# A change to a kernel

A Trainium2 kernel in raw Bass. Each change is traced through the code before it is run; then its result is given, and at the end why.

## The inputs

From the reference program:

~~~python
D_MODEL = 1024
BATCH = 1
SEQ = 256
DEPTH = 2
HEAD_DIM = 64
A_HEADS = 4
A_KV_HEADS = 2
A_GROUP = A_HEADS // A_KV_HEADS
A_WINDOW = 128
B_HEADS = 4
B_Q_RANK = 256
B_KV_RANK = 128
B_NOPE = 64
B_ROPE = 32
B_V = HEAD_DIM
ROPE_THETA = 10000.0
C_HEADS = 8
C_KV_HEADS = 2
C_GROUP = C_HEADS // C_KV_HEADS
C_CMP_BLOCK = 32
C_CMP_STRIDE = 16
C_CMP_HIDDEN = 128
C_SEL_BLOCK = 64
C_SEL_TOP = 16
C_WINDOW = 512
Q_BLOCK = 128
SEL_Q_BLOCK = 64
D_FF = 4096
N_EXPERTS = 8
TOP_K = 2
D_FF_EXPERT = 3584
NORM_EPS = 1e-6
NEG_INF = -1e30
A_Q_COLS = A_HEADS * HEAD_DIM
A_KV_COLS = A_KV_HEADS * HEAD_DIM
C_Q_COLS = C_HEADS * HEAD_DIM
C_KV_COLS = C_KV_HEADS * HEAD_DIM
C_GATE_COLS = C_HEADS * 3
IN_SPLITS = (A_Q_COLS, A_KV_COLS, A_KV_COLS, B_Q_RANK, B_KV_RANK, B_ROPE, C_Q_COLS,
             C_KV_COLS, C_KV_COLS, C_KV_COLS, C_KV_COLS, C_KV_COLS, C_KV_COLS, C_GATE_COLS)
N_IN = sum(IN_SPLITS)
MIX_WIDTH = A_HEADS * HEAD_DIM + B_HEADS * B_V + C_HEADS * HEAD_DIM
~~~

The reference program's inputs, by name, type and shape:

~~~text
x: float32 [1, 256, 1024]
positions: int32 [1, 256]
w_in: float32 [2, 1024, 2232]
a_sinks: float32 [2, 4]
g_cq: float32 [2, 256]
w_uq: float32 [2, 256, 384]
g_ckv: float32 [2, 128]
w_ukv: float32 [2, 128, 512]
c_w1_k: float32 [2, 32, 64, 128]
c_w2_k: float32 [2, 128, 64]
c_pe_k: float32 [2, 32, 64]
c_w1_v: float32 [2, 32, 64, 128]
c_w2_v: float32 [2, 128, 64]
c_pe_v: float32 [2, 32, 64]
g_oa: float32 [2, 256]
g_ob: float32 [2, 256]
g_oc: float32 [2, 512]
w_o: float32 [2, 1024, 1024]
g_pre_mix: float32 [2, 1024]
g_post_mix: float32 [2, 1024]
g_pre_ffn: float32 [2, 1024]
g_post_ffn: float32 [2, 1024]
ffn_w_gate: float32 [1, 1024, 4096]
ffn_w_up: float32 [1, 1024, 4096]
ffn_w_down: float32 [1, 4096, 1024]
moe_router: float32 [1, 1024, 8]
moe_w_gate: float32 [1, 8, 1024, 3584]
moe_w_up: float32 [1, 8, 1024, 3584]
moe_w_down: float32 [1, 8, 3584, 1024]
~~~

## The kernel

This version passes the check below. Parts that the changes do not touch are left out, as marked.

~~~python
from contextlib import ExitStack
import numpy as np
import concourse.bass as bass
from concourse import mybir
ALU = mybir.AluOpType
ACT = mybir.ActivationFunctionType
F32 = mybir.dt.float32
BF16 = mybir.dt.bfloat16
F32R = mybir.dt.float32r
I32 = mybir.dt.int32
AX_X = mybir.AxisListType.X
P = 128
D = 1024
S = 256
NT = S // P
DEPTH = 2
KD = D // P
EPS = 1e-6
HEAD = 64
A_HEADS, A_KV, A_WINDOW = 4, 2, 128
B_HEADS, B_QR, B_KVR, B_NOPE, B_ROPE = 4, 256, 128, 64, 32
C_HEADS, C_KV = 8, 2
CMP_BLOCK, CMP_STRIDE = 32, 16
N_CMP = (S - CMP_BLOCK) // CMP_STRIDE + 1
D_FF, D_FFE, N_EXP = 4096, 3584, 8
N_IN = 2232
QK_SCALE = HEAD ** -0.5
# ... lines 28 to 36 left out
PIECE = 2048
RING = 6
SPLITS = 3
FCH = 512
ECH = D_FFE // FCH
# ... lines 42 to 49 stand in the diff
MOE_AT = MIXER_AT[1] + N_MIXER
A_SLOPES = [2.0 ** (-8.0 * (i + 1) / A_HEADS) for i in range(A_HEADS)]
C_SLOPES = [2.0 ** (-8.0 * (i + 1) / C_HEADS) for i in range(C_HEADS)]
# ... lines 53 to 56 left out
CONSTS = [("ident", P), ("tri", P), ("iota", P), ("dist_a", SPAN), ("dist_c", SPAN), ("mask_b", SPAN),
          ("dist_cmp", NT * N_CMP), ("inv_freq", B_ROPE // 2), ("has_cmp", NT)]
# ... lines 59 to 64 left out
def constants():
# ... lines 66 to 68 left out
    cend = np.arange(N_CMP) * CMP_STRIDE + CMP_BLOCK - 1
# ... lines 70 to 84 left out
        self.sem, self.per_round = sem, per_round
    def at(self, rnd, k):
        return rnd * self.per_round + k
def decoder_kernel(nc, x_in, pos_in, consts_in, w, out):
    with ExitStack() as ctx:
        def sb(name, shape, dt=F32):
            return ctx.enter_context(nc.sbuf_tensor(name, shape, dt))
        def stage(name, per_round):
            return Stage(ctx.enter_context(nc.semaphore(name)), per_round)
        ps = ctx.enter_context(nc.psum_tensor("ps", [P, 8, 512], F32))
        def view(t, off, dims, p0=0, np_=P):
            pitch = 1
            for n in t.shape[1:]:
                pitch *= n
            return bass.AP(t, p0 * pitch + off, [[pitch, np_]] + [list(d) for d in dims])
        zone_at = -(-nc.sbuf_base // 32) * 32
        zone = sb("zone", [P, 16384])
        def split_view(name, off, dims):
            return nc.alloc_sbuf_tensor_at(name, [P] + dims, F32R, offset=zone_at + 4 * off)
        raw = sb("raw", [P, RING, PIECE])
# ... lines 105 to 111 left out
        w_uq = sb("w_uq", [P, 2, 384])
        w_ukv = sb("w_ukv", [P, 512])
        w2 = sb("w2", [P, 2, HEAD])
        pe_raw = sb("pe_raw", [16, 2, P])
        pe_t = sb("pe_t", [P, 2, 16])
# ... lines 117 to 120 left out
        g_cq = sb("g_cq", [P, DEPTH, 2])
        g_ckv = sb("g_ckv", [P, DEPTH])
# ... lines 123 to 130 left out
        kc_t = sb("kc_t", [P, 16])
        mean = sb("mean", [P, 8])
# ... lines 133 to 139 left out
        gate = sb("gate", [P, NT, 3 * C_HEADS])
# ... lines 141 to 159 left out
        HN, HT, FO = 0, 2048, 4096
        hn = zv(HN, NT, D)
# ... lines 162 to 170 left out
        Z = 6144
        aq_t = zv(Z, 2, S)
        akv = zv(Z + 512, 512)
# ... lines 174 to 176 left out
        KS, KW, XS, BL = Z + 2048, Z + 2560, Z + 3072, Z + 4096
        ksv = zv(KS, 512)
        kwv = zv(KW, 512)
        bl = zv(BL, NT, 416)
        CQN = BL + 832
        cqn_t = zv(CQN, 3, S)
        qn = zv(CQN + 768, NT, 256)
        kvb = zv(CQN + 1280, NT, 512)
        ROPE_IN = CQN + 2304
        ROPE_A, ROPE_B, ROPE_O = ROPE_IN + 320, ROPE_IN + 640, ROPE_IN + 960
        p_cmp = zv(ROPE_IN, 16, 32)
# ... lines 188 to 205 left out
        small_landed = stage("small_landed", 0)
# ... lines 207 to 230 left out
        proj_out_a = stage("proj_out_a", 7)
        proj_out_d = stage("proj_out_d", 6)
        lat_sq = stage("lat_sq", 4)
        lat_ready = stage("lat_ready", 1)
        lat_turned = stage("lat_turned", 2)
        latt_ready = stage("latt_ready", 2)
        latup_done = stage("latup_done", 4)
        latup_out = stage("latup_out", 4)
        kv_out = stage("kv_out", 2)
        qk_ready = stage("qk_ready", 1)
        qk_turned = stage("qk_turned", 3)
        qk_out = stage("qk_out", 3)
        pe_turned = stage("pe_turned", 1)
        blk_ready = stage("blk_ready", 2)
# ... lines 245 to 296 left out
        y_ready = stage("y_ready", 0)
        scattered = stage("scattered", 0)
        added = stage("added", 0)
# ... lines 300 to 305 stand in the diff
            def load(n, r, src, k):
                if n >= RING or not isinstance(r, int):
                    wait_piece(sp, lo_ready, n - RING, r)
                width = src.shape[-1]
# ... lines 310 to 316 stand in the diff
                     [:, HALF_F * i:HALF_F * (i + 1), :], HALF_F)
            def up_pieces(n, r, wt, ch):
                for half in range(2):
                    load(n + half, r, wt.rearrange("(p k) (c n) -> c p k n", k=KD, n=FCH)[ch]
# ... lines 321 to 325 left out
            def w1_load(layer):
                if layer:
                    sp.wait_ge(hid_done.sem, hid_done.at(layer - 1, 2))
                for i, name in enumerate(("c_w1_k", "c_w1_v")):
                    sp.dma_start(w1[:, i, :].rearrange("p (a e) -> p a e", e=P),
                                 w[name][layer].rearrange("(a b) d e -> (b d) a e", b=2)).then_inc(w1_landed.sem, 16)
            def aux_loads(layer):
                if layer:
                    sp.wait_ge(ckv_done.sem, ckv_done.at(layer - 1, 2))
                    sp.wait_ge(latup_done.sem, latup_done.at(layer - 1, 4))
                for dst, src in (
                    (w_uq[:, :, :], w["w_uq"][layer].rearrange("(p k) n -> p k n", k=2)),
                    (w_ukv[:, :], w["w_ukv"][layer]),
                    (w2[:, 0, :], w["c_w2_k"][layer]),
# ... lines 340 to 411 left out
        def _(pool):
            chain = [0]
            def to_rstd(a, n, stage_in, count, stage_out):
                pool.wait_ge(stage_in.sem, count)
                chain[0] += 1
                pool.tensor_scalar(var[:, a:a + n], mean[:, a:a + n], EPS, None, ALU.add).then_inc(pool_chain.sem, 1)
# ... lines 418 to 434 left out
        def _(pe):
            ident = c("ident")
# ... lines 437 to 440 left out
            def piece_view(n, off, dims):
                at = n % SPLITS * PIECE + off
                return view(w_hi, at, dims), view(w_lo, at, dims)
            def turn_h(b):
                for t in range(NT):
                    pe.wait_ge(hn_ready.sem, hn_ready.at(b, t + 1))
                    for half in range(2):
                        for k in range(4):
                            last = pe.transpose(ps[:, 2 * t + half, k * P:(k + 1) * P],
                                                view(zone, HN + t * D + 4 * half + k, [[KD, P]]), ident)
                        last.then_inc(hn_turned.sem, 1)
            def project(layer):
                def begin(i):
                    wait_piece(pe, lo_ready, MIXER_AT[layer] + i, 0)
# ... lines 455 to 461 stand in the diff
                                      k == 0, k == KD - 1)
                    return last
                def token_major(bank, col, i, a, n, t):
                    for k in range(KD):
                        last = passes(ps[:, bank, col:col + n],
                                      (h_hi[:, k, t * P:(t + 1) * P], h_lo[:, k, t * P:(t + 1) * P]),
                                      wcols(i, k, a, n), k == 0, k == KD - 1)
                    return last
                def keys_values(bank, i):
                    feature_major(bank, 0, i, 0)
                    for t in range(NT):
# ... lines 473 to 515 stand in the diff
                    for t in range(NT):
                        last = pe.transpose(ps[:, 3, k * S + t * P:k * S + (t + 1) * P],
# ... lines 518 to 535 stand in the diff
                    pe.wait_ge(blk_ready.sem, blk_ready.at(layer, i + 1))
                    for a in range(16):
                        last = pe.matmul(ps[:, 6, 32 * i:32 * i + 30],
# ... lines 539 to 544 stand in the diff
                        last = pe.transpose(ps[:, 3, pair * S + t * P:pair * S + (t + 1) * P],
                                            qn[:, t, pair * P:(pair + 1) * P], ident)
                last.then_inc(qk_turned.sem, 1)
# ... lines 548 to 554 stand in the diff
                    for t in range(NT):
                        last = pe.transpose(ps[:, 7, i * S + t * P:i * S + (t + 1) * P],
                                            zone[:, ROPE_O + i * S + t * P:ROPE_O + i * S + (t + 1) * P], ident)
# ... lines 558 to 573 stand in the diff
                        last = pe.matmul(ps[:, 6 + g, (t * 4 + j) * 16:(t * 4 + j) * 16 + N_CMP],
# ... lines 575 to 580 stand in the diff
                    n, r = slice(64 * half, 64 * half + 64), slice(32 * h, 32 * h + 32)
                    return ([(qn_t[n, pair, :], kn_t[n, pair, :]), (qkr_t[r, 0, :], qkr_t[r, 1, :])],
                            lambda t: kvb[:, t, 256 + h * HEAD:256 + (h + 1) * HEAD])
                g, j = divmod(h, 2 if kind == "A" else 4)
                q = aq_t if kind == "A" else cq_t
                kv = {"A": akv, "S": ksv, "W": kwv}[kind]
                n = slice(64 * g, 64 * g + 64)
                return ([(q[n, j, :], kv[n, 0:S])],
                        lambda t: kv[:, S + t * P + g * HEAD:S + t * P + (g + 1) * HEAD])
            def o_place(kind, h, t):
                if kind in "AB":
                    return ps[:, 4 + (kind == "B"), t * 256 + h * HEAD:t * 256 + (h + 1) * HEAD]
                return ps[:, (6 if kind == "S" else 4) + t, h * HEAD:(h + 1) * HEAD]
            def attention(layer):
                pe.wait_ge(cs_exp.sem, cs_exp.at(layer, 1))
                for t in range(NT):
                    for g in range(2):
                        last = pe.transpose(ps[:, 2, (2 * t + g) * P:(2 * t + g + 1) * P],
                                            view(zone, ROPE_IN + (t * 8 + 4 * g) * 32, [[1, P]]), ident)
# ... lines 600 to 779 left out
                expert(base + N_EXP - 1, True)
            pe.wait_ge(con_landed.sem, 16)
            pe.wait_ge(setup_done.sem, 2)
# ... lines 783 to 789 stand in the diff
                if layer % 2 == 0:
                    dense()
                else:
# ... lines 793 to 800 left out
        def _(act):
            for i, name in enumerate(("g_pre_mix", "g_pre_ffn")):
                act.dma_start(view(g_pre, i * KD, [[2 * KD, DEPTH], [1, KD]]),
                              w[name].rearrange("l (p k) -> p l k", k=KD)).then_inc(gpre_landed.sem, 16)
            act.dma_start(con[:, :], consts_in).then_inc(con_landed.sem, 16)
            def small(dst, src):
                act.dma_start(dst, src).then_inc(small_landed.sem, 16)
            for t in range(NT):
                small(pos_i[:, t:t + 1], pos_in[0, t * P:(t + 1) * P].rearrange("(p o) -> p o", o=1))
            for name, p0, n in (("g_oa", 0, 32), ("g_ob", 32, 32), ("g_oc", 64, 64)):
                small(g_out[p0:p0 + n, :, :], w[name].rearrange("l (p k) -> p l k", k=KD))
            small(g_cq[:, :, :], w["g_cq"].rearrange("l (p k) -> p l k", k=2))
            for layer in range(DEPTH):
                small(g_ckv[:, layer:layer + 1], w["g_ckv"][layer].rearrange("(p o) -> p o", o=1))
            small(sinks[:, :, :], bass.AP(w["a_sinks"].tensor, 0, [[0, P], [1, DEPTH * A_HEADS]]))
            small(router[:, :, :], w["moe_router"][0].rearrange("(p k) e -> p k e", k=KD))
            def square_mean(dst, src, junk, width):
                return act.activation(junk, src, ACT.Square, scale=float(width) ** -0.5, accum_out=dst)
            def split(n, r, words=PIECE):
                act.wait_ge(slot_landed[n % RING].sem, r * 16 + 16 * (n // RING + 1))
                if n >= SPLITS or not isinstance(r, int):
                    wait_piece(act, piece_used, n - SPLITS, r)
                act.activation(w_hi[:, n % SPLITS, 0:words], raw[:, n % RING, 0:words], ACT.Copy
# ... lines 824 to 830 stand in the diff
                    act.wait_ge(gained.sem, gained.at(b, i + 1))
                    act.activation(dst[:, 4 * half:4 * half + 4, t * P:(t + 1) * P],
                                   ps[:, i, :].rearrange("p (k n) -> p k n", k=4), ACT.Copy).then_inc(hi.sem, 1)
            def pre_norm(b):
                for t in range(NT):
                    if b == 0:
                        act.wait_ge(x_landed.sem, 16 * NT)
                    else:
                        act.wait_ge(x_updated.sem, x_updated.at(b - 1, t + 1))
                    square_mean(mean[:, t:t + 1], x[:, t, :], hn[:, t, :], D).then_inc(pre_sq.sem, 1)
            def post_norm(b, src):
                for t in range(NT):
                    square_mean(mean[:, t:t + 1], src(t), hn[:, t, :], D).then_inc(post_sq.sem, 1)
            def mixer(layer):
                def copied(i):
# ... lines 846 to 900 stand in the diff
                        act.wait_ge(max_ready.sem, max_ready.at(layer, j + 1))
                        act.activation(sc_sb[:, j % 5, 0:P], sc_sb[:, j % 5, 0:P], ACT.Exp, bias=nmax[:, j, 0:1],
                                       accum_out=rsum[:, j, 0:1])
                        act.activation(sc_sb[:, j % 5, P:SPAN], sc_sb[:, j % 5, P:SPAN], ACT.Exp, bias=nmax[:, j, 1:2],
                                       accum_out=rsum[:, j, 1:2]).then_inc(probs_ready.sem, 1)
                    if j == 5:
                        act.wait_ge(sink_arg.sem, sink_arg.at(layer, 1))
                        act.activation(sink_e[:, :, :], sink_e[:, :, :], ACT.Exp).then_inc(sink_exp.sem, 1)
                    i = j - 3
                    if i >= 0 and i < NJ and i % 2 == 0:
# ... lines 911 to 913 left out
                        act.activation(pt[:, 0, :], ps[:, 2, 0:SPAN], ACT.Copy).then_inc(pt_ready_a.sem, 1)
                    if j in (8, 12, 16):
                        split(w_o_at + (j - 8) // 4, 0)
                act.wait_ge(o_out.sem, o_out.at(layer, 4))
                for t in range(NT):
                    for g, (a, n) in enumerate(((0, 256), (256, 256), (512, 512))):
                        square_mean(mean[:, 3 * t + g:3 * t + g + 1], o_all[:, t, a:a + n], hn[:, t, a:a + n], n
# ... lines 921 to 932 left out
            def split_act(step, tiles):
                act.wait_ge(act_turned.sem, step)
                act.activation(act_hi[:, 0:tiles, :], ps[:, 2:2 + tiles, :], ACT.Copy).then_inc(acthi_ready.sem, 1)
# ... lines 936 to 945 left out
            for layer in range(DEPTH):
# ... lines 947 to 965 left out
                else:
                    act.wait_ge(route_arg.sem, 1)
                    act.activation(rt[:, 10, 0:2], rt[:, 9, 0:2], ACT.Exp).then_inc(route_exp.sem, 1)
# ... lines 969 to 974 left out
            def expert(e, last_one):
# ... lines 976 to 985 left out
                act.activation(y_sb, ps[:, 4:6, :], ACT.Copy).then_inc(y_ready.sem, 1)
# ... lines 987 to 1018 left out
        def _(dve):
            chain = [0]
            def link(ins):
                chain[0] += 1
                ins.then_inc(dve_chain.sem, 1)
                dve.wait_ge(dve_chain.sem, chain[0])
            def rest(n, r, words=PIECE):
                wait_piece(dve, hi_ready, n, r)
                dve.tensor_tensor(w_lo[:, n % SPLITS, 0:words], raw[:, n % RING, 0:words],
                                  w_hi[:, n % SPLITS, 0:words].bitcast(F32), ALU.subtract).then_inc(lo_ready.sem, 1)
# ... lines 1029 to 1045 left out
            def pre_norm(b, pieces):
                for t in range(NT):
                    dve.wait_ge(pre_rstd.sem, pre_rstd.at(b, t + 1))
                    dve.tensor_scalar(hn[:, t, :], x[:, t, :], rstd[:, t:t + 1], None, ALU.mult
                                      ).then_inc(hn_ready.sem, 1)
                for n, words in pieces:
                    rest(n, 0, words)
                rest_rows(hn_turned, h_gained, hhi_ready, h_ready, h_lo, h_hi, g_pre, b)
            def post_norm(b, src):
                dve.wait_ge(gpost_landed.sem, gpost_landed.at(b, 16))
                for t in range(NT):
                    dve.wait_ge(post_rstd.sem, post_rstd.at(b, t + 1))
                    hv = hn[:, t, :].rearrange("p (n c) -> p n c", n=2)
                    link(dve.scalar_tensor_tensor(out=hv, in0=src(t), scalar=rstd[:, t:t + 1],
                                                  in1=g_post[:, :].rearrange("p (n c) -> p n c", n=2),
                                                  op0=ALU.mult, op1=ALU.mult))
                    dve.tensor_tensor(x[:, t, :], x[:, t, :], hn[:, t, :], ALU.add).then_inc(x_updated.sem, 1)
            def mixer(layer):
# ... lines 1064 to 1104 stand in the diff
                        last = dve.tensor_tensor(view(zone, HN + i * 480 + g * 15, [[30, 16], [1, 15]]),
# ... lines 1106 to 1129 stand in the diff
                                    view(ps, bank * 512 + 64, [[96, 4], [1, 32]])).then_inc(latup_out.sem, 1)
                    link(dve.tensor_copy(view(zone, ROPE_IN + t * 160 + 128, [[1, 32]]), bl[:, t, 384:416]))
                    rope_in = view(zone, ROPE_IN + t * 160, [[32, 5], [16, 2], [1, 16]])
                    cos = view(sincos, 32 + t * 16, [[0, 5], [0, 2], [1, 16]])
                    sin = view(sincos, t * 16, [[0, 5], [0, 2], [1, 16]])
                    dve.tensor_tensor(view(zone, ROPE_A + t * 160, [[32, 5], [16, 2], [1, 16]]), rope_in, cos, ALU.mult)
                    link(dve.tensor_tensor(view(zone, ROPE_B + t * 160, [[32, 5], [16, 2], [1, 16]]), rope_in, sin,
                                           ALU.mult))
                    for half, op in ((0, ALU.subtract), (1, ALU.add)):
                        dve.tensor_tensor(view(zone, ROPE_O + t * P + half * 16, [[32, 4], [1, 16]]),
                                          view(zone, ROPE_A + t * 160 + half * 16, [[32, 4], [1, 16]]),
                                          view(zone, ROPE_B + t * 160 + (1 - half) * 16, [[32, 4], [1, 16]]), op)
                        last = dve.tensor_tensor(view(zone, ROPE_O + S + t * P + half * 16, [[32, 4], [1, 16]]),
                                                 view(zone, ROPE_A + t * 160 + 128 + half * 16, [[0, 4], [1, 16]]),
                                                 view(zone, ROPE_B + t * 160 + 128 + (1 - half) * 16, [[0, 4], [1, 16]]),
# ... lines 1145 to 1166 stand in the diff
                    last = dve.scalar_tensor_tensor(out=view(zone, ROPE_IN + h * 32, [[256, NT], [1, N_CMP]]),
                                                    in0=c("dist_cmp").rearrange("p (t n) -> p t n", t=NT),
                                                    scalar=C_SLOPES[h],
                                                    in1=view(ps, (6 + h // 4) * 512 + h % 4 * 16, [[64, NT], [1, N_CMP]]),
                                                    op0=ALU.mult, op1=ALU.add)
                link(last)
# ... lines 1173 to 1178 stand in the diff
                        if first:
                            a, _ = COL["has_cmp"]
                            link(dve.scalar_tensor_tensor(out=gscale[:, t, :], in0=r(t), scalar=con[:, a + t:a + t + 1],
                                                          in1=g, op0=ALU.mult, op1=ALU.mult))
                        else:
                            link(dve.tensor_tensor(gscale[:, t, :], r(t), g, ALU.mult))
                    for t in range(NT):
                        src = ps[:, (4 if branch == 2 else 6) + t, :].rearrange("p (h d) -> p h d", h=8)
                        fac = view(gscale, t * 8, [[1, 8], [0, HEAD]])
                        dst = o_all[:, t, 512:1024]
                        if first:
                            last = dve.tensor_tensor(dst.rearrange("p (h d) -> p h d", h=8), src, fac, ALU.mult)
                        else:
                            link(dve.tensor_tensor(c_tmp.rearrange("p (h d) -> p h d", h=8), src, fac, ALU.mult))
                            last = dve.tensor_tensor(dst, dst, c_tmp, ALU.add)
# ... lines 1194 to 1196 left out
                def copy_o(kind, j0):
                    for t in range(NT):
                        bank, col = (4, 0) if kind == "A" else (5, 256)
                        last = dve.tensor_tensor(o_all[:, t, col:col + 256].rearrange("p (h d) -> p h d", h=4),
                                                 ps[:, bank, t * 256:(t + 1) * 256].rearrange("p (h d) -> p h d", h=4),
# ... lines 1202 to 1298 left out
            def rotary_setup():
                link(dve.tensor_copy(pos_f[:, :], pos_i[:, :]))
                dve.tensor_scalar(neg_sinks[:, :, :], sinks[:, :, :], -1.0, None, ALU.mult)
                for t in range(NT):
                    for i in range(2):
                        last = dve.tensor_scalar(ang[:, i, t, :], c("inv_freq"), pos_f[:, t:t + 1], None, ALU.mult)
                link(last)
                dve.tensor_scalar(turns[:, 0, :, :], ang[:, 0, :, :], 1.0 / TWO_PI, None, ALU.mult)
                link(dve.tensor_scalar(turns[:, 1, :, :], ang[:, 1, :, :], 1.0 / TWO_PI, 0.25, ALU.mult, ALU.add))
                link(dve.tensor_scalar(turns[:, :, :, :], turns[:, :, :, :], ROUND, None, ALU.add))
                link(dve.tensor_scalar(turns[:, :, :, :], turns[:, :, :, :], ROUND, None, ALU.subtract))
                a2, t2 = (v[:, :, :, :].rearrange("p a t n -> p (a t n)") for v in (ang, turns))
                for part in (PI_1, PI_2, PI_3):
                    link(dve.scalar_tensor_tensor(out=a2, in0=t2, scalar=-part, in1=a2, op0=ALU.mult, op1=ALU.add))
                link(dve.tensor_scalar(ang[:, 1, :, :], ang[:, 1, :, :], float(np.pi / 2), None, ALU.add))
                dve.tensor_scalar(a2, a2, SIN_MAX, -SIN_MAX, ALU.min, ALU.max).then_inc(sin_ready.sem, 1)
# ... lines 1315 to 1353 left out
            def expert(e, ei, last_one):
                r = e * ECH
                for t in range(NT):
                    dve.tensor_scalar(sel_w[:, t, :], c("iota"), rt[:, 6, bass.ds(ei + t * 8, 1)],
                                      rt[:, 5, bass.ds(ei + t * 8, 1)], ALU.is_equal, ALU.mult).then_inc(selw_ready.sem, 1)
# ... lines 1359 to 1375 left out
                for i in range(4):
# ... lines 1377 to 1379 left out
                    dve.tensor_tensor(f, f, ps[:, 6 + n, :], ALU.add).then_inc(added.sem, 1)
# ... lines 1381 to 1395 left out
            def moe_pass(base):
                r, step = base * ECH, base * ECH + DCH + 1
                select(0)
                if base:
                    for i in range(3):
                        rest(MOE_AT + i, r)
                take_gathered(base)
                for i in (3, 4, 5):
                    rest(MOE_AT + i, r)
                product(MOE_AT + 3, r, step, 1)
                rest(MOE_AT + 6, r)
                rest_act(step, 1)
                for i in (7, 8, 9):
                    rest(MOE_AT + i, r)
                with dve.Fori(base, base + N_EXP - 1) as e:
                    expert(e, e - base if base else e, False)
                expert(base + N_EXP - 1, N_EXP - 1, True)
            setup()
            dve.wait_ge(con_landed.sem, 16)
            dve.wait_ge(gpre_landed.sem, 32)
            for layer in range(DEPTH):
                pre_norm(2 * layer, [(MIXER_AT[layer] + i, PIECE) for i in range(2)])
                mixer(layer)
                b0 = (DENSE_AT, MOE_AT)[layer]
                pre_norm(2 * layer + 1, [(b0 + 2, PIECE)])
                if layer % 2 == 0:
                    for i in (3, 4, 5):
                        rest(DENSE_AT + i, 0)
                    product(DENSE_AT + 3, 0, 1, NT)
                    rest(DENSE_AT + 6, 0)
                    rest_act(1, NT)
                    for i in (7, 8, 9):
                        rest(DENSE_AT + i, 0)
# ... lines 1429 to 1438 left out
            with dve.If(more > 0):
                dve.tensor_scalar(rt[:, 6, :], rt[:, 6, :], -float(P), None, ALU.add).then_inc(slots_shifted.sem, 1)
# ... lines 1441 to 1444 left out
N_SMALL = NT + 3 + 1 + DEPTH + 2
# ... lines 1446 to 1463 left out
~~~

## The check

Each version is built for the chip and then run in the instruction-level simulator with its race detector on. The run must end, and the outputs must be finite and agree with the reference within bounds. A version can fail by a data race, a semaphore race, a deadlock, NaN or inf, wrong values, a read of memory that it has not written, or a refusal by the build. The simulator fills memory that was never written with NaN and refuses most reads of bytes that still belong to an earlier tile.

## Change 1, to the kernel above

~~~diff
--- before.py
+++ after.py
@@ -42,8 +42,10 @@
 DCH = D_FF // FCH
 HALF_K = PIECE // FCH
 HALF_F = PIECE // D
-W_IN_CUTS = (0, 256, 512, 768, 928, 1184, 1440, 1696, 1952, 2208, N_IN)
-N_W_IN = len(W_IN_CUTS) - 1
+(LATENT_A, LATENT_B, CMP_IN, A_Q, A_KEYS, C_Q0, C_Q1, SEL_KEYS, WIN_KEYS, GATES) = range(10)
+W_IN_COLS = ((512, 768), (768, 928), (1440, 1696), (0, 256), (256, 512), (928, 1184), (1184, 1440),
+             (1696, 1952), (1952, 2208), (2208, N_IN))
+N_W_IN = len(W_IN_COLS)
 N_MIXER = N_W_IN + KD // HALF_F
 MIXER_AT = (0, N_MIXER + 6 * DCH)
 DENSE_AT = N_MIXER
@@ -300,6 +302,7 @@
         dve_chain = stage("dve_chain", 0)
         def wait_piece(eng, stage_, n, r):
             eng.wait_ge(stage_.sem, r * RING + (n + 1))
+        LAT_KV_BANKS = (7, 2)
         block = ctx.enter_context(nc.Block())
         @block.sync
         def _(sp):
@@ -310,7 +313,7 @@
                 sp.dma_start(raw[:, n % RING, 0:k * width].rearrange("p (k n) -> p k n", k=k), src
                              ).then_inc(slot_landed[n % RING].sem, 16)
             def w_in_piece(layer, i):
-                a, b = W_IN_CUTS[i], W_IN_CUTS[i + 1]
+                a, b = W_IN_COLS[i]
                 load(MIXER_AT[layer] + i, 0, w["w_in"][layer].rearrange("(p k) n -> p k n", k=KD)[:, :, a:b], KD)
             def w_o_piece(layer, i):
                 load(MIXER_AT[layer] + N_W_IN + i, 0, w["w_o"][layer].rearrange("(p k) n -> p k n", k=KD)
@@ -455,7 +458,7 @@
                 def end(last):
                     last.then_inc(piece_used.sem, 1)
                 def wcols(i, k, a, n):
-                    return piece_view(MIXER_AT[layer] + i, k * (W_IN_CUTS[i + 1] - W_IN_CUTS[i]) + a, [[1, n]])
+                    return piece_view(MIXER_AT[layer] + i, k * (W_IN_COLS[i][1] - W_IN_COLS[i][0]) + a, [[1, n]])
                 def feature_major(bank, col, i, a):
                     for k in range(KD):
                         last = passes(ps[:, bank, col:col + S], wcols(i, k, a, P), (h_hi[:, k, :], h_lo[:, k, :]),
@@ -473,43 +476,19 @@
                         last = token_major(bank, S + t * P, i, P, P, t)
                     return last
                 pe.wait_ge(h_ready.sem, h_ready.at(2 * layer, 4))
-                begin(0)
-                for j in range(2):
-                    last = feature_major(0, j * S, 0, j * P)
-                end(last)
-                begin(1)
-                end(keys_values(1, 1))
-                for i, col, n in ((2, 0, 256), (3, 256, 160)):
+                for i, col, n in ((LATENT_A, 0, 256), (LATENT_B, 256, 160)):
                     begin(i)
                     for t in range(NT):
                         last = token_major(2 + t, col, i, 0, n, t)
                     end(last)
-                for g in range(2):
-                    begin(4 + g)
+                for i, bank in ((CMP_IN, 6), (A_Q, 0)):
+                    begin(i)
                     for j in range(2):
-                        last = feature_major(4 + g, j * S, 4 + g, j * P)
+                        last = feature_major(bank, j * S, i, j * P)
                     end(last)
-                begin(6)
-                for j in range(2):
-                    last = feature_major(6, j * S, 6, j * P)
-                end(last)
-                begin(7)
-                pe.wait_ge(proj_out_a.sem, proj_out_a.at(layer, 1))
-                end(keys_values(0, 7))
-                begin(8)
-                pe.wait_ge(proj_out_d.sem, proj_out_d.at(layer, 1))
-                end(keys_values(1, 8))
-                begin(9)
-                pe.wait_ge(proj_out_a.sem, proj_out_a.at(layer, 2))
-                for t in range(NT):
-                    last = token_major(2, t * 24, 9, 0, 24, t)
-                end(last)
-            def prepare(layer):
-                pe.wait_ge(proj_out_a.sem, proj_out_a.at(layer, 4))
-                pe.wait_ge(proj_out_d.sem, proj_out_d.at(layer, 4))
                 pe.wait_ge(aux_landed.sem, aux_landed.at(layer + 1, 0))
                 for i in range(2):
-                    last = pe.transpose(ps[:, 4, i * 16:(i + 1) * 16], pe_raw[:, i, :], ident[0:16, 0:16])
+                    last = pe.transpose(ps[:, 7, i * 16:(i + 1) * 16], pe_raw[:, i, :], ident[0:16, 0:16])
                 last.then_inc(pe_turned.sem, 1)
                 pe.wait_ge(lat_ready.sem, lat_ready.at(layer, 1))
                 for k in range(2):
@@ -518,18 +497,18 @@
                                             view(zone, BL + t * 416 + k, [[2, P]]), ident)
                 last.then_inc(lat_turned.sem, 1)
                 for t in range(NT):
-                    last = pe.transpose(ps[:, 5, t * P:(t + 1) * P], bl[:, t, 256:384], ident)
+                    last = pe.transpose(ps[:, 2, t * P:(t + 1) * P], bl[:, t, 256:384], ident)
                 last.then_inc(lat_turned.sem, 1)
+                begin(A_KEYS)
+                end(keys_values(1, A_KEYS))
                 pe.wait_ge(latt_ready.sem, latt_ready.at(layer, 2))
-                pe.wait_ge(proj_out_d.sem, proj_out_d.at(layer, 6))
-                pe.wait_ge(proj_out_a.sem, proj_out_a.at(layer, 7))
                 for t in range(NT):
                     for k in range(2):
-                        last = pe.matmul(ps[:, (7, 0)[t], 0:384], cqn_t[:, k, t * P:(t + 1) * P], w_uq[:, k, :],
+                        last = pe.matmul(ps[:, 4 + t, 0:384], cqn_t[:, k, t * P:(t + 1) * P], w_uq[:, k, :],
                                          start=(k == 0), stop=(k == 1))
                     last.then_inc(latup_done.sem, 1)
                 for t in range(NT):
-                    pe.matmul(ps[:, 1 + t, :], cqn_t[:, 2, t * P:(t + 1) * P], w_ukv[:, :],
+                    pe.matmul(ps[:, LAT_KV_BANKS[t], :], cqn_t[:, 2, t * P:(t + 1) * P], w_ukv[:, :],
                               start=True, stop=True).then_inc(latup_done.sem, 1)
                 pe.wait_ge(w1_landed.sem, w1_landed.at(layer, 32))
                 for i in range(2):
@@ -539,6 +518,12 @@
                                          w1[:, i, a * P:(a + 1) * P],
                                          blk[:, i, a * 30:(a + 1) * 30], start=(a == 0), stop=(a == 15))
                     last.then_inc(hid_done.sem, 1)
+                for g in range(2):
+                    begin(C_Q0 + g)
+                    pe.wait_ge(latup_out.sem, latup_out.at(layer, g + 1))
+                    for j in range(2):
+                        last = feature_major(4 + g, j * S, C_Q0 + g, j * P)
+                    end(last)
                 pe.wait_ge(qk_ready.sem, qk_ready.at(layer, 1))
                 for pair in range(2):
                     for t in range(NT):
@@ -548,7 +533,7 @@
                 pe.wait_ge(kv_out.sem, kv_out.at(layer, 2))
                 for pair in range(2):
                     for t in range(NT):
-                        last = pe.transpose(ps[:, 5, pair * S + t * P:pair * S + (t + 1) * P],
+                        last = pe.transpose(ps[:, 2, pair * S + t * P:pair * S + (t + 1) * P],
                                             kvb[:, t, pair * P:(pair + 1) * P], ident)
                 last.then_inc(qk_turned.sem, 1)
                 for i in range(2):
@@ -558,16 +543,21 @@
                 last.then_inc(qk_turned.sem, 1)
                 pe.wait_ge(gelu_ready.sem, gelu_ready.at(layer, 1))
                 for g in range(2):
-                    last = pe.matmul(ps[64 * g:64 * g + 64, 4, 64:64 + N_CMP], w2[:, 0, :],
+                    last = pe.matmul(ps[64 * g:64 * g + 64, 6, 64:64 + N_CMP], w2[:, 0, :],
                                      hid[:, 0, g * 15:g * 15 + 15], start=True, stop=True)
                 last.then_inc(ckv_done.sem, 1)
                 for i in range(4):
                     for g in range(2):
-                        last = pe.matmul(ps[32 * i:32 * i + N_CMP, 4, 128 + g * HEAD:128 + (g + 1) * HEAD],
+                        last = pe.matmul(ps[32 * i:32 * i + N_CMP, 6, 128 + g * HEAD:128 + (g + 1) * HEAD],
                                          hid[:, 0, 32 + g * 15:32 + g * 15 + 15], w2[:, 1, :], start=True, stop=True)
                 last.then_inc(ckv_done.sem, 1)
+                begin(SEL_KEYS)
+                pe.wait_ge(proj_out_a.sem, proj_out_a.at(layer, 3))
+                end(keys_values(0, SEL_KEYS))
                 pe.wait_ge(ckv_out.sem, ckv_out.at(layer, 1))
                 pe.wait_ge(qk_out.sem, qk_out.at(layer, 3))
+                pe.wait_ge(proj_out_a.sem, proj_out_a.at(layer, 5))
+                pe.wait_ge(proj_out_d.sem, proj_out_d.at(layer, 5))
                 for t in range(NT):
                     for h in range(C_HEADS):
                         g, j = divmod(h, 4)
@@ -575,6 +565,14 @@
                                          cq_t[64 * g:64 * g + 64, j, t * P:(t + 1) * P],
                                          kc_t[64 * g:64 * g + 64, 0:N_CMP], start=True, stop=True)
                 last.then_inc(cs_done.sem, 1)
+                begin(WIN_KEYS)
+                end(keys_values(1, WIN_KEYS))
+                begin(GATES)
+                for t in range(NT):
+                    last = token_major(4, t * 24, GATES, 0, 24, t)
+                end(last)
+                pe.wait_ge(proj_out_a.sem, proj_out_a.at(layer, 7))
+                pe.wait_ge(proj_out_d.sem, proj_out_d.at(layer, 6))
             def operands(kind, h):
                 if kind == "B":
                     half, pair = h % 2, h // 2
@@ -783,7 +781,6 @@
             for layer in range(DEPTH):
                 turn_h(2 * layer)
                 project(layer)
-                prepare(layer)
                 attention(layer)
                 output_projection(layer)
                 turn_h(2 * layer + 1)
@@ -824,7 +821,7 @@
                                ).then_inc(hi_ready.sem, 1)
             def split_w_in(layer, *pieces):
                 for i in pieces:
-                    split(MIXER_AT[layer] + i, 0, KD * (W_IN_CUTS[i + 1] - W_IN_CUTS[i]))
+                    split(MIXER_AT[layer] + i, 0, KD * (W_IN_COLS[i][1] - W_IN_COLS[i][0]))
             def split_rows(gained, hi, dst, b):
                 for i in range(4):
                     t, half = divmod(i, 2)
@@ -846,55 +843,59 @@
                     wait_piece(act, piece_used, MIXER_AT[layer] + i, 0)
                 split_w_in(layer, 0, 1, 2)
                 split_rows(h_gained, hhi_ready, h_hi, 2 * layer)
-                copied(0)
+                split_w_in(layer, 3)
+                copied(LATENT_B)
+                act.activation(bl[:, 0, :], ps[:, 2, 0:416], ACT.Copy).then_inc(proj_out_a.sem, 1)
+                act.wait_ge(proj_out_a.sem, proj_out_a.at(layer, 1))
+                act.wait_ge(proj_out_d.sem, proj_out_d.at(layer, 1))
+                for t in range(NT):
+                    square_mean(mean[:, 2 * t:2 * t + 1], bl[:, t, 0:256], hn[:, t, 0:256], 256).then_inc(lat_sq.sem, 1)
+                    square_mean(mean[:, 2 * t + 1:2 * t + 2], bl[:, t, 256:384], hn[:, t, 256:384], 128
+                                ).then_inc(lat_sq.sem, 1)
+                split_w_in(layer, 4)
+                copied(CMP_IN)
+                for g in range(2):
+                    last = act.activation(view(zone, XS + g * S, [[512, 2], [1, S]], 0, 64),
+                                          ps[64 * g:64 * g + 64, 6, :].rearrange("p (i n) -> p i n", i=2), ACT.Copy)
+                last.then_inc(proj_out_a.sem, 1)
+                split_w_in(layer, 5)
+                copied(A_Q)
                 for h in range(A_HEADS):
                     g, j = divmod(h, 2)
                     last = act.activation(aq_t[64 * g:64 * g + 64, j, :],
                                           ps[64 * (h % 2):64 * (h % 2) + 64, 0, (h // 2) * S:(h // 2 + 1) * S],
                                           ACT.Copy, scale=QK_SCALE)
                 last.then_inc(proj_out_a.sem, 1)
-                split_w_in(layer, 3, 4, 5)
-                copied(3)
-                act.activation(bl[:, 0, :], ps[:, 2, 0:416], ACT.Copy).then_inc(proj_out_a.sem, 1)
-                act.wait_ge(proj_out_a.sem, proj_out_a.at(layer, 2))
-                act.wait_ge(proj_out_d.sem, proj_out_d.at(layer, 2))
-                split_w_in(layer, 6)
-                for t in range(NT):
-                    square_mean(mean[:, 2 * t:2 * t + 1], bl[:, t, 0:256], hn[:, t, 0:256], 256).then_inc(lat_sq.sem, 1)
-                    square_mean(mean[:, 2 * t + 1:2 * t + 2], bl[:, t, 256:384], hn[:, t, 256:384], 128
-                                ).then_inc(lat_sq.sem, 1)
+                split_w_in(layer, 6, 7)
                 if layer == 0:
                     act.wait_ge(sin_ready.sem, 1)
                     act.activation(sincos[:, :, :, :], ang[:, :, :, :], ACT.Sin).then_inc(sin_done.sem, 1)
-                for g in range(2):
-                    copied(4 + g)
+                for t in range(NT):
+                    act.wait_ge(latup_done.sem, latup_done.at(layer, 3 + t))
+                    act.activation(view(zone, CQN + 1280 + t * 512, [[64, 4], [256, 2], [1, 64]]),
+                                   ps[:, LAT_KV_BANKS[t], :].rearrange("p (h i d) -> p h i d", h=4, i=2), ACT.Copy
+                                   ).then_inc(kv_out.sem, 1)
+                split_w_in(layer, 8)
+                def even_queries(g):
+                    copied(C_Q0 + g)
                     act.activation(view(zone, Z + 1024, [[512, 2], [1, S]], 64 * g, 64),
                                    ps[0:64, 4 + g, :].rearrange("p (j n) -> p j n", j=2), ACT.Copy, scale=QK_SCALE
                                    ).then_inc(proj_out_a.sem, 1)
-                    split_w_in(layer, 7 + g)
-                copied(6)
-                for g in range(2):
-                    last = act.activation(view(zone, XS + g * S, [[512, 2], [1, S]], 0, 64),
-                                          ps[64 * g:64 * g + 64, 6, :].rearrange("p (i n) -> p i n", i=2), ACT.Copy)
-                last.then_inc(proj_out_a.sem, 1)
-                split_w_in(layer, 9)
-                copied(7)
-                act.activation(ksv, ps[:, 0, :], ACT.Copy).then_inc(proj_out_a.sem, 1)
-                copied(9)
-                act.activation(gate[:, :, :], ps[:, 2, 0:48].rearrange("p (t n) -> p t n", t=NT), ACT.Exp, scale=-1.0
-                               ).then_inc(proj_out_a.sem, 1)
-                for t in range(NT):
-                    act.wait_ge(latup_done.sem, latup_done.at(layer, 3 + t))
-                    act.activation(view(zone, CQN + 1280 + t * 512, [[64, 4], [256, 2], [1, 64]]),
-                                   ps[:, 1 + t, :].rearrange("p (h i d) -> p h i d", h=4, i=2), ACT.Copy
-                                   ).then_inc(kv_out.sem, 1)
+                even_queries(0)
                 act.wait_ge(gelu_arg.sem, gelu_arg.at(layer, 1))
                 act.activation(hid[:, 2, 0:62], hid[:, 1, 0:62], ACT.Exp, scale=-GELU_C).then_inc(gelu_exp.sem, 1)
-                for i, bank in ((0, 3), (1, 5), (2, 7)):
+                even_queries(1)
+                split_w_in(layer, 9)
+                for i, bank in ((0, 3), (1, 2), (2, 7)):
                     act.wait_ge(qk_turned.sem, qk_turned.at(layer, i + 1))
                     act.activation(zv(QN_T + 512 * i, 512), ps[:, bank, :], ACT.Copy).then_inc(qk_out.sem, 1)
+                copied(SEL_KEYS)
+                act.activation(ksv, ps[:, 0, :], ACT.Copy).then_inc(proj_out_a.sem, 1)
                 act.wait_ge(cs_arg.sem, cs_arg.at(layer, 1))
                 act.activation(p_cmp[:, :, 0:N_CMP], p_cmp[:, :, 0:N_CMP], ACT.Exp).then_inc(cs_exp.sem, 1)
+                copied(GATES)
+                act.activation(gate[:, :, :], ps[:, 4, 0:48].rearrange("p (t n) -> p t n", t=NT), ACT.Exp, scale=-1.0
+                               ).then_inc(proj_out_a.sem, 1)
                 w_o_at = MIXER_AT[layer] + N_W_IN
                 for j in range(NJ + 3):
                     if j < NJ:
@@ -1064,41 +1065,31 @@
                 def projected(i):
                     wait_piece(dve, piece_used, MIXER_AT[layer] + i, 0)
                 def rest_w_in(i):
-                    rest(MIXER_AT[layer] + i, 0, KD * (W_IN_CUTS[i + 1] - W_IN_CUTS[i]))
+                    rest(MIXER_AT[layer] + i, 0, KD * (W_IN_COLS[i][1] - W_IN_COLS[i][0]))
                 rest_w_in(2)
-                if layer == 0:
-                    dve.wait_ge(small_landed.sem, 16 * N_SMALL)
-                    rotary_setup()
                 rest_w_in(3)
-                projected(1)
-                dve.tensor_copy(akv, ps[:, 1, :]).then_inc(proj_out_d.sem, 1)
-                rest_w_in(4)
-                rest_w_in(5)
-                projected(3)
+                projected(LATENT_B)
                 dve.tensor_copy(bl[:, 1, :], ps[:, 3, 0:416]).then_inc(proj_out_d.sem, 1)
-                rest_w_in(6)
-                for g in range(2):
-                    projected(4 + g)
-                    dve.tensor_scalar(view(zone, Z + 1024 + 256, [[512, 2], [1, S]], 64 * g, 64),
-                                      ps[64:128, 4 + g, :].rearrange("p (j n) -> p j n", j=2), QK_SCALE, None, ALU.mult
-                                      ).then_inc(proj_out_d.sem, 1)
-                    rest_w_in(7 + g)
                 dve.wait_ge(lat_rstd.sem, lat_rstd.at(layer, 1))
                 for t in range(NT):
                     for i, (a, n) in enumerate(((0, 256), (256, 128))):
                         last = dve.tensor_scalar(bl[:, t, a:a + n], bl[:, t, a:a + n], rstd[:, 2 * t + i:2 * t + i + 1],
                                                  None, ALU.mult)
                 last.then_inc(lat_ready.sem, 1)
-                rest_w_in(9)
-                dve.wait_ge(pe_turned.sem, pe_turned.at(layer, 1))
-                link(dve.tensor_copy(pe_t[:, :, :], ps[:, 4, 0:32].rearrange("p (i a) -> p i a", i=2)))
-                projected(6)
-                dve.wait_ge(proj_out_a.sem, proj_out_a.at(layer, 5))
+                rest_w_in(4)
+                projected(CMP_IN)
+                dve.wait_ge(proj_out_a.sem, proj_out_a.at(layer, 2))
                 for g in range(2):
                     last = dve.tensor_copy(view(zone, XS + g * S, [[512, 2], [1, 255]], 64, 64),
                                            view(ps, 6 * 512 + 1, [[256, 2], [1, 255]], 64 * g, 64))
                 last.then_inc(proj_out_d.sem, 1)
-                dve.wait_ge(proj_out_d.sem, proj_out_d.at(layer, 5))
+                rest_w_in(5)
+                if layer == 0:
+                    dve.wait_ge(small_landed.sem, 16 * N_SMALL)
+                    rotary_setup()
+                dve.wait_ge(pe_turned.sem, pe_turned.at(layer, 1))
+                link(dve.tensor_copy(pe_t[:, :, :], ps[:, 7, 0:32].rearrange("p (i a) -> p i a", i=2)))
+                dve.wait_ge(proj_out_d.sem, proj_out_d.at(layer, 2))
                 dve.wait_ge(lat_sq.sem, lat_sq.at(layer, 4))
                 for i in range(2):
                     for g in range(2):
@@ -1106,24 +1097,21 @@
                                                  view(zone, XS + i * 512 + g * 256, [[2, 16], [16, 15]]),
                                                  view(pe_t, i * 16, [[1, 16], [0, 15]]), ALU.add)
                     last.then_inc(blk_ready.sem, 1)
-                for i, (bank, n) in enumerate(((3, 2), (5, 1))):
-                    dve.wait_ge(lat_turned.sem, lat_turned.at(layer, i + 1))
-                    if i == 0:
-                        dve.tensor_tensor(cqn_t[:, 0:2, :], ps[:, 3, :].rearrange("p (k n) -> p k n", k=2),
-                                          view(g_cq, layer * 2, [[1, 2], [0, S]]), ALU.mult).then_inc(latt_ready.sem, 1)
-                    else:
-                        dve.tensor_scalar(cqn_t[:, 2, :], ps[:, 5, 0:S], g_ckv[:, layer:layer + 1], None, ALU.mult
-                                          ).then_inc(latt_ready.sem, 1)
-                projected(8)
-                dve.tensor_copy(kwv, ps[:, 1, :]).then_inc(proj_out_d.sem, 1)
-                dve.wait_ge(proj_out_a.sem, proj_out_a.at(layer, 7))
-                link(dve.tensor_scalar(gate[:, :, :], gate[:, :, :], 1.0, None, ALU.add))
-                link(dve.reciprocal(gate[:, :, :], gate[:, :, :]))
+                dve.wait_ge(lat_turned.sem, lat_turned.at(layer, 1))
+                dve.tensor_tensor(cqn_t[:, 0:2, :], ps[:, 3, :].rearrange("p (k n) -> p k n", k=2),
+                                  view(g_cq, layer * 2, [[1, 2], [0, S]]), ALU.mult).then_inc(latt_ready.sem, 1)
+                dve.wait_ge(lat_turned.sem, lat_turned.at(layer, 2))
+                dve.tensor_scalar(cqn_t[:, 2, :], ps[:, 2, 0:S], g_ckv[:, layer:layer + 1], None, ALU.mult
+                                  ).then_inc(latt_ready.sem, 1)
+                rest_w_in(6)
+                projected(A_KEYS)
+                dve.tensor_copy(akv, ps[:, 1, :]).then_inc(proj_out_d.sem, 1)
+                rest_w_in(7)
                 if layer == 0:
                     dve.wait_ge(sin_done.sem, 1)
                 for t in range(NT):
                     dve.wait_ge(latup_done.sem, latup_done.at(layer, t + 1))
-                    bank = (7, 0)[t]
+                    bank = 4 + t
                     dve.tensor_copy(view(zone, CQN + 768 + t * 256, [[64, 4], [1, 64]]),
                                     view(ps, bank * 512, [[96, 4], [1, 64]]))
                     dve.tensor_copy(view(zone, ROPE_IN + t * 160, [[32, 4], [1, 32]]),
@@ -1145,22 +1133,31 @@
                                                  op)
                 last.then_inc(qk_ready.sem, 1)
                 dve.wait_ge(qk_ready.sem, qk_ready.at(layer, 1))
-                link(dve.memset(p_cmp, 0.0))
                 dve.wait_ge(hid_done.sem, hid_done.at(layer, 2))
                 link(dve.tensor_copy(hid[:, 0, 0:62], ps[:, 6, 0:62]))
                 link(dve.tensor_tensor(hid[:, 1, 0:62], hid[:, 0, 0:62], hid[:, 0, 0:62], ALU.mult))
                 link(dve.tensor_scalar(hid[:, 1, 0:62], hid[:, 1, 0:62], 0.044715, 1.0, ALU.mult, ALU.add))
                 dve.tensor_tensor(hid[:, 1, 0:62], hid[:, 1, 0:62], hid[:, 0, 0:62], ALU.mult).then_inc(gelu_arg.sem, 1)
+                link(dve.memset(p_cmp, 0.0))
+                rest_w_in(8)
+                def odd_queries(g):
+                    projected(C_Q0 + g)
+                    dve.tensor_scalar(view(zone, Z + 1024 + 256, [[512, 2], [1, S]], 64 * g, 64),
+                                      ps[64:128, 4 + g, :].rearrange("p (j n) -> p j n", j=2), QK_SCALE, None, ALU.mult
+                                      ).then_inc(proj_out_d.sem, 1)
+                odd_queries(0)
                 dve.wait_ge(gelu_exp.sem, gelu_exp.at(layer, 1))
                 link(dve.tensor_scalar(hid[:, 2, 0:62], hid[:, 2, 0:62], 1.0, None, ALU.add))
                 link(dve.reciprocal(hid[:, 3, 0:62], hid[:, 2, 0:62]))
                 dve.tensor_tensor(hid[:, 0, 0:62], hid[:, 0, 0:62], hid[:, 3, 0:62], ALU.mult
                                   ).then_inc(gelu_ready.sem, 1)
+                odd_queries(1)
+                rest_w_in(9)
                 dve.wait_ge(ckv_done.sem, ckv_done.at(layer, 2))
-                dve.tensor_copy(kc_t[:, 0:N_CMP], ps[:, 4, 64:64 + N_CMP])
+                dve.tensor_copy(kc_t[:, 0:N_CMP], ps[:, 6, 64:64 + N_CMP])
                 for i in range(4):
                     last = dve.tensor_copy(v_cmp[32 * i:32 * i + N_CMP, :, HEAD * i:HEAD * (i + 1)],
-                                           ps[32 * i:32 * i + N_CMP, 4, 128:256].rearrange("p (g d) -> p g d", g=2))
+                                           ps[32 * i:32 * i + N_CMP, 6, 128:256].rearrange("p (g d) -> p g d", g=2))
                 last.then_inc(ckv_out.sem, 1)
                 dve.wait_ge(cs_done.sem, cs_done.at(layer, 1))
                 for h in range(C_HEADS):
@@ -1173,6 +1170,11 @@
                 link(dve.tensor_reduce(cmax[:, :], p_cmp[:, :, 0:N_CMP], AX_X, ALU.max, negate=True))
                 dve.tensor_tensor(p_cmp[:, :, 0:N_CMP], p_cmp[:, :, 0:N_CMP], view(cmax, 0, [[1, 16], [0, N_CMP]]), ALU.add
                                   ).then_inc(cs_arg.sem, 1)
+                projected(WIN_KEYS)
+                dve.tensor_copy(kwv, ps[:, 1, :]).then_inc(proj_out_d.sem, 1)
+                dve.wait_ge(proj_out_a.sem, proj_out_a.at(layer, 7))
+                link(dve.tensor_scalar(gate[:, :, :], gate[:, :, :], 1.0, None, ALU.add))
+                link(dve.reciprocal(gate[:, :, :], gate[:, :, :]))
                 def gated(branch, r, first):
                     for t in range(NT):
                         g = view(gate, t * 24 + branch, [[3, 8]])
~~~

### Trace

1. Hunks in order.
   - The column cuts become `W_IN_COLS`, with ten pieces in a new order: latent A/B, CMP_IN, A_Q, A_KEYS, C_Q0/1, SEL_KEYS, WIN_KEYS, GATES.
   - `LAT_KV_BANKS = (7, 2)` is added. The loader and `wcols` use the new table.
   - PE: `project` absorbs `prepare`, and banks and waits are reassigned. There is a new wait on `latup_out`, and waits on `proj_out_a` 3, 5, 7 and `proj_out_d` 5, 6.
   - ACT: the mixer is reordered. Kv up-projections are read from banks 7 and 2, gates from bank 4.
   - DVE: the mixer is reordered. `pe_t` is read from bank 7, latent up-projections from banks 4 and 5, compressed keys from bank 6. The memset of `p_cmp` and the gate arithmetic move later.

2. Do the columns still cover the weights? Pieces 0 to 9 hold 256, 160, 256, 256, 256, 256, 256, 256, 256 and 24 columns, 2232 in all, which is `N_IN`. The widest is 8 * 256 = 2048 words, which is `PIECE`. The count stays 10, so `MIXER_AT` is unmoved.

3. Do the renumbered counts of `proj_out_a` and `proj_out_d` match? ACT increments for `bl` 1, XS 2, `aq_t` 3, even queries 4 and 5, `ksv` 6, gate 7, and the stage has 7 per round. DVE increments for `bl` 1, XS odd 2, `akv` 3, odd queries 4 and 5, `kwv` 6, with 6 per round. Both totals agree in both layers.

4. Banks on the PE, layer 0, first part.
   - Banks 2 and 3 hold the latents. ACT reads bank 2 and DVE reads bank 3. The transposes into 3 and 2 follow `lat_ready`, which follows `lat_rstd`, fed by `lat_sq`, which ACT starts only after `proj_out_a` 1 and `proj_out_d` 1. Closed.
   - Bank 7 takes the `pe_raw` transposes, read by DVE into `pe_t` through `link`. The kv product goes into bank 7 after `latt_ready` 2, which DVE issues after that link. Bank 2's earlier contents are read by the very instruction that raises `latt_ready` to 2. Closed.
   - Bank 6 holds CMP_IN. The hidden product waits for `blk_ready`, which DVE raises after `proj_out_a` 2 and `proj_out_d` 2. Closed.

5. Banks, second part. The latent queries go to `ps[:, 4 + t, 0:384]`. C_Q0 and C_Q1 reuse banks 4 and 5 behind `latup_out`. In layer 0 the values are 1 and 2, and DVE raises `latup_out` once for each t, so both waits are met.
   - The compressed products in bank 6 at column 64 follow `gelu_ready`, after DVE's copy of columns 0 to 61.
   - SEL_KEYS in bank 0 waits for `proj_out_a` 3, the copy of A_Q.
   - The scores in banks 6 and 7 wait for `ckv_out` and `qk_out` 3.
   - WIN_KEYS in bank 1 comes after `proj_out_d` 5, past `akv` at 3. GATES in bank 4 comes after both fives, past all query reads.
   
   Layer 0's banks hold.

6. Can the ring of three split slots stall in layer 0? `split` for piece n waits for `piece_used` of n - 3.
   - ACT's piece 7 waits for A_KEYS on PE, which needs `lo_ready` of piece 4 and `lat_ready`, both earlier on DVE.
   - The Sin activation waits for `sin_ready`, which DVE raises before its latent turns and before it waits for `sin_done`.
   - Piece 8 waits for C_Q0, which needs `latup_out` 1. DVE reaches that after `rest_w_in(7)` and `sin_done`, both already supplied.
   - Piece 9 waits for C_Q1, which needs `latup_out` 2. That was given before `rest_w_in(8)`.
   
   No cycle in layer 0.

7. SBUF reuse. `p_cmp` lies at `ROPE_IN` for 512 words, over `ROPE_A`. The memset now follows the gelu arithmetic and comes after DVE's `qk_ready` wait. PE's later transposes read `ROPE_O`, at `ROPE_IN + 960`, outside those words. The scores are written only after `cs_done`. Blocks in `HN` still wait for `lat_sq` 4, after ACT's junk writes. The definition of `QN_T` is left out, so its overlap is not judged.

8. The new wait in layer 1, with numbers. The stage is `latup_out = stage("latup_out", 4)`, and `at` returns `rnd * self.per_round + k`. The wait is `pe.wait_ge(latup_out.sem, latup_out.at(layer, g + 1))`. For layer 1, g = 0 it demands 1 * 4 + 1 = 5; for g = 1 it demands 6.

   Who increments? The only printed line is `view(ps, bank * 512 + 64, [[96, 4], [1, 32]])).then_inc(latup_out.sem, 1)`, inside `for t in range(NT)` with NT = 2. That gives 2 in layer 0 and at most 2 more in layer 1, so 4 in all. The declared 4 per round fits an arrangement where the kv copies also counted here, but those copies raise `kv_out`. Is there another consumer in the old code that depended on 4 per round? Neither the removed PE lines nor their context wait on `latup_out`, so a wrong per-round number did no harm before.

   Do the neighbours differ? `latup_done`, also 4 per round, receives two increments from the query products and two from the kv products, so its layer-1 targets are met. `kv_out` has 2 per round and 2 increments. Only `latup_out` is short.

   Could an unseen line supply the other two? ACT's mixer up to the attention loop and DVE's preparation are printed in full, and neither does. The omitted ranges include attention, feed-forward and load code, and nothing printed points to an increment there.

9. What follows in layer 1. PE reaches `begin(C_Q0)` and then halts with the semaphore at 4 against 5. ACT's `split_w_in(layer, 8)` waits for `piece_used` of piece 5, which PE never gives. DVE's `rest_w_in(8)` waits for that piece's `hi_ready`. All three wait with no further source of increments, on every schedule. Layer 0 passes this point, since its targets were 1 and 2.

10. Weighing. The bank hand-overs in layer 0 are each closed by a named wait, and no race was found there. The shortage on `latup_out` is certain in layer 1 from the printed lines and is met before any output is finished. The remaining doubt is an increment in omitted code. The forecast is a hang: PE waits for 5 on a semaphore that stops at 4.

Verdict before the run: it deadlocks (chance of passing: 5 in 100).

### Result

The version read memory that it had not written, or went out of bounds.

~~~text
RuntimeError: Attempt to read data for sbuf tensor raw (id: 7) accessed memory that's partially uninitialized
~~~

## Trying a fix

The message says that a read of `raw` touched words never written; it names no line or slot. The printed cause is DVE's pre-norm call, which passes `PIECE` = 2048 words for pieces 0 and 1. Before the change both pieces were 256 columns wide. `W_IN_COLS` now makes piece 1 `LATENT_B`, 768 to 928: `load` writes 8 * 160 = 1280 words of slot 1. ACT's `split_w_in` reads 1280, but `rest` subtracts over 2048, so in layer 0 it reads 768 unwritten words. The repair must give `rest` each piece's own width; padding the load would be spurious. The later `rest_w_in` and `split_w_in` calls already do so. Separately, `latup_out` is raised twice a layer in the printed code, against 4 declared; the new layer 1 waits for 5 and 6 need 2 per round.

~~~diff
--- before.py
+++ after.py
@@ -238,5 +238,5 @@
         latt_ready = stage("latt_ready", 2)
         latup_done = stage("latup_done", 4)
-        latup_out = stage("latup_out", 4)
+        latup_out = stage("latup_out", 2)
         kv_out = stage("kv_out", 2)
         qk_ready = stage("qk_ready", 1)
@@ -1417,5 +1417,5 @@
             dve.wait_ge(gpre_landed.sem, 32)
             for layer in range(DEPTH):
-                pre_norm(2 * layer, [(MIXER_AT[layer] + i, PIECE) for i in range(2)])
+                pre_norm(2 * layer, [(MIXER_AT[layer] + i, KD * (W_IN_COLS[i][1] - W_IN_COLS[i][0])) for i in range(2)])
                 mixer(layer)
                 b0 = (DENSE_AT, MOE_AT)[layer]
~~~

Piece 0 still gets 2048 words and piece 1 gets 1280, equal to its load and its split, so no unwritten word of slot 1 is read. With 2 per round, the layer 1 waits on `latup_out` ask for 3 and 4, which DVE's two copies supply. The risk lies in left-out lines: where `QN_T` lies now that projections run after its copies, where the auxiliary loads stand in the loader's order, and any other use of `latup_out`. A pass is more likely than not. Chance of passing: 80 in 100.

The patched version passed the check.

The run confirms that the two hunks together suffice for the check; it tested neither alone, and the patched version was not run on a chip. The width hunk cures the unwritten read, and the count hunk makes the declared total equal to the two printed increments a layer. Neither adds a wait, and the new piece order and banks stay whole. The forecast's risks over `QN_T`, the loader's order and other uses of `latup_out` were guesses at left-out lines.

## Why change 1 failed

The rule that decides the case is the check's own: a version fails by a read of memory that it has not written. Before the change, `W_IN_CUTS` made the first two pieces full slots, so the fixed length was right.

On a chip this read alone would be harmless by the code: the junk goes to `w_lo` beyond word 1280, and `wcols` indexes piece 1 only up to 7 * 160 + 160 = 1280 (not run).

The second fault has its own rule: `at` multiplies the round by the declared count, so where a later round is waited on, that count has to equal the increments that a round supplies. Before the change no printed line waited on `latup_out`. Unrepaired, the layer 1 wait would stall a chip as well (not run).

The trace in hindsight. No step visited DVE's `pre_norm` call. Step 2 recorded "256, 160" and then said "The widest is 8 * 256 = 2048 words, which is `PIECE`". That checks that the pieces fit a slot, but not that every reader uses the piece's own length. The call and `rest` are both printed; setting their length beside piece 1's load shows the unwritten tail.

Step 6 followed later pieces through the ring by semaphore counts, so it could not show the fault either. Step 9's "Layer 0 passes this point" is false under the check, because the run stops in layer 0's `pre_norm`, before `mixer`. Step 8's shortage, 4 against 5, follows from the printed lines, and the patched version mends it, though no run tested that hunk alone. Step 10 ranked it first although it belongs to layer 1, so its forecast of a hang is false for this run.

To carry over. When a change reorders pieces of unequal width, recompute for each piece number the words loaded, split and read at every consumer, including callers outside the diff that use a fixed length.
